# A change to a kernel

A Trainium2 kernel in Tile. Each change is traced through the code before it is run; then its result is given, and at the end why.

## The inputs

From the reference program:

~~~python
D_MODEL = 1024
BATCH = 1
SEQ = 256
DEPTH = 2
MEM_LEN = 256
MLA_HEADS = 8
MLA_NOPE_DIM = 64
MLA_ROPE_DIM = 32
MLA_V_DIM = 64
Q_LORA_RANK = 384
KV_LORA_RANK = 256
ROPE_THETA = 10000.0
DIL_HEADS = 8
DIL_HEAD_DIM = 64
DIL_PATTERNS = ((128, 1), (512, 4), (2048, 16))
N_BUCKETS = 32
MAX_DISTANCE = 2048
X_HEADS = 4
X_HEAD_DIM = D_MODEL // X_HEADS
D_FF = 4 * D_MODEL
Q_BLOCK = 128
EPS = 1e-6
MLA_WIDTH = MLA_HEADS * MLA_V_DIM
DIL_WIDTH = DIL_HEADS * DIL_HEAD_DIM
MIX_WIDTH = MLA_WIDTH + DIL_WIDTH
MLA_QK_DIM = MLA_NOPE_DIM + MLA_ROPE_DIM
IN_WIDTH = Q_LORA_RANK + KV_LORA_RANK + MLA_ROPE_DIM + 3 * DIL_WIDTH
DEPTH_2 = 1
D_MIX = D_MODEL
HEAD_DIM = 64
SG_WIDTH = D_MIX // 2
SG_GROUPS = SG_WIDTH // HEAD_DIM
SG_CHUNK = 128
NSA_WIDTH = D_MIX - SG_WIDTH
NSA_HEADS = NSA_WIDTH // HEAD_DIM
NSA_KV_HEADS = 2
NSA_GROUP = NSA_HEADS // NSA_KV_HEADS
KV_WIDTH = NSA_KV_HEADS * HEAD_DIM
N_BRANCH = 3
CMP_BLOCK = 32
CMP_STRIDE = 16
CMP_HIDDEN = 256
SLC_BLOCK = 64
def setup_inputs(seed=0):
    out = dict(first_inputs(seed))
    for name, value in second_inputs(seed + 1).items():
        if name != "x":
            out[name + "_2"] = value
    return out
def setup_inputs(seed=0):
    import zlib
    import numpy as np
    out = dict(_drawn_inputs(seed))
    spreads = {}
    factors = {'norm_mix_g_2': 2.695,
     'sg_ln_g_2': 8.0,
     'sg_ln_b_2': 8.0,
     'sg_b_2': 2.82,
     'q_norm_g_2': 8.0,
     'k_norm_g_2': 8.0,
     'cmp_b1_2': 8.0,
     'cmp_b2_2': 8.0,
     'mix_out_g_2': 3.217,
     'norm_mem_g_2': 8.0,
     'mem_kv_norm_g_2': 8.0,
     'mem_q_norm_g_2': 8.0,
     'mem_k_norm_g_2': 8.0,
     'norm_ffn_g_2': 7.173}
    for name, (base, spread) in spreads.items():
        noise = np.random.default_rng([zlib.crc32(name.encode()), seed]).standard_normal(out[name].shape)
        drawn = base * np.exp(spread * noise) if base else spread * noise
        out[name] = __import__('jax').numpy.asarray(drawn.astype(out[name].dtype))
    for name, factor in factors.items():
        out[name] = (out[name] * factor).astype(out[name].dtype)
    return out
~~~

## The kernel

This version passes the check below. Parts that the changes do not touch are left out, as marked.

~~~python
import math
from contextlib import ExitStack
import numpy as np
import concourse.bass as bass
import concourse.tile as tile
from concourse import bacc, mybir
from concourse.bass_utils import run_bass_kernel_spmd
F32 = mybir.dt.float32
F32R = mybir.dt.float32r
BF16 = mybir.dt.bfloat16
I32 = mybir.dt.int32
AF = mybir.ActivationFunctionType
ALU = mybir.AluOpType
AX = mybir.AxisListType.X
PSUM = bass.MemoryType.PSUM
DRAM = bass.MemoryType.DRAM
D = 1024
T = 256
EPS = 1e-6
NEG = -1.0e30
TWO_PI = 2.0 * math.pi
C1 = 6.28125
C2 = float(np.float32(round((TWO_PI - C1) * 2.0 ** 22) / 2.0 ** 22))
C3 = float(np.float32(TWO_PI - C1 - C2))
MAGIC = 12582912.0
PI_LO = float(np.nextafter(np.float32(math.pi), np.float32(0)))
IDENT, TRI, CM, VALID, BLK, ROPE, ONES, NCOL = 0, 128, 256, 286, 288, 296, 300, 301
# ... lines 28 to 57 left out
def body(nc, tc, I, out, ctx, dbg=None):
    def pool(name, bufs=1, space=None):
        kw = {} if space is None else {"space": space}
        return ctx.enter_context(tc.tile_pool(name=name, bufs=bufs, **kw))
# ... lines 62 to 70 left out
    memp = pool("memp", 1)
    psp = pool("psp", 1, PSUM)
    drp = pool("drp", 1, DRAM)
    def ps(shape, tag="ps"):
        return psp.tile(shape, F32, tag=tag, name=tag, bufs=4 if tag == "ps" else 2)
    def sm(n, f=False):
        if f:
            return smp.tile([128, n], F32, tag="smf", name="smf", bufs=4)
        return smp.tile([128, n], F32, tag="sm", name="sm")
    def smd():
        return smp.tile([128, 16], F32, tag="den", name="den", bufs=8)
    def sc(shape, f=False):
        if f:
            return scp.tile(shape, F32, tag="scf", name="scf", bufs=2)
        return scp.tile(shape, F32, tag="sc", name="sc")
    def s8(shape, dt=F32, nm="s8"):
        return s8p.tile(shape, dt, tag="s8", name=nm)
    V, A, G, PE = nc.vector, nc.scalar, nc.gpsimd, nc.tensor
    cm = const.tile([128, NCOL], F32, name="cm")
    x = [const.tile([128, D], F32, name=f"x{t}") for t in range(2)]
    junk = const.tile([128, 512], BF16, name="junk")
    mhalf = const.tile([128, 16], F32, name="mhalf")
    epst = const.tile([128, 16], F32, name="epst")
    idb = const.tile([128, 128], BF16, name="idb")
    trib = const.tile([128, 128], BF16, name="trib")
    gT1 = const.tile([128, 74], F32, name="gT1")
    gT2 = const.tile([128, 90], F32, name="gT2")
    ones1 = const.tile([1, 128], F32, name="ones1")
    gatep = [const.tile([128, 2, 8, 3], F32, name="gate")]
    ident = cm[:, IDENT:IDENT + 128]
    def load_w(src, m, n, g=None):
        raw = rawp.tile([128, 1024], F32, tag="raw", name="raw")
        hl = whlp.tile([128, 2, 1024], F32R, tag="whl", name="whl")
# ... lines 104 to 116 left out
        return hi, lo
    def wsrc(w, k0, m, c0, n):
        return w[k0 * 128:(k0 + m) * 128, c0:c0 + n].rearrange("(m p) n -> p m n", p=128)
    def mm3(o, sh, sl, mh, ml, start, stop):
        PE.matmul(o, sh, mh, start=start, stop=False, skip_group_check=True)
        PE.matmul(o, sh, ml, start=False, stop=False, skip_group_check=True)
        PE.matmul(o, sl, mh, start=False, stop=stop, skip_group_check=True)
    def load_all(w, KT, c0, n, gc=None):
        m = min(KT, 1024 // n)
        res = []
        for k0 in range(0, KT, m):
            mm = min(m, KT - k0)
            hi, lo = load_w(wsrc(w, k0, mm, c0, n), mm, n,
                            None if gc is None else [gc[k0 + i] for i in range(mm)])
            for i in range(mm):
                res.append((hi[:, i], lo[:, i]))
        return res
    def projA(ws, xT, t, cols, tag="ps"):
        banks = [ps([128, n], tag) for _, n in cols]
        KT = len(ws)
        for k, (hi, lo) in enumerate(ws):
            xh, xl = xT[0][:, k, t * 128:t * 128 + 128], xT[1][:, k, t * 128:t * 128 + 128]
            for b, (c, n) in zip(banks, cols):
                mm3(b, xh, xl, hi[:, c:c + n], lo[:, c:c + n], k == 0, k == KT - 1)
        return banks
    def projB(ws, xT, nch, tag="ps", k0=0):
        banks = [ps([128, 2, 256], tag) for _ in range((nch + 1) // 2)]
        KT = len(ws)
        for k, (hi, lo) in enumerate(ws):
            for c in range(nch):
                mm3(banks[c // 2][:, c % 2], hi[:, c * 128:c * 128 + 128], lo[:, c * 128:c * 128 + 128],
                    xT[0][:, k0 + k], xT[1][:, k0 + k], k == 0 and c % 2 == 0, k == KT - 1)
        return banks
    def rsqrt_eps(ms, n=1, f=False, ms2=None):
        a = sm(16, f)
        G.tensor_tensor(out=a[:, :n], in0=ms, in1=epst[:, :n], op=ALU.add)
        if ms2 is not None:
            G.tensor_tensor(out=a[:, :n], in0=a[:, :n], in1=ms2, op=ALU.add)
        r = sm(16, f)
        G.tensor_tensor(out=r[:, :n], in0=a[:, :n], in1=mhalf[:, :n], op=ALU.pow)
        return r
    def split_evac(b, hi, lo):
        A.activation(hi, b, AF.Copy)
        V.tensor_tensor(out=lo, in0=b, in1=hi.bitcast(F32), op=ALU.subtract)
    def transp_split(src, t, dst, k0, nb, tag="tp"):
        for i in range(0, nb, 4):
            n = min(4, nb - i)
            b = ps([128, 4, 128], tag)
            for j in range(n):
                PE.transpose(b[:, j], src[:, (i + j) * 128:(i + j + 1) * 128], ident)
            sl = slice(t * 128, t * 128 + 128)
            split_evac(b[:, :n], dst[0][:, k0 + i:k0 + i + n, sl], dst[1][:, k0 + i:k0 + i + n, sl])
    def pre_norm(xt, t, dst, f=False):
        ms = sm(16, f)
        for i in range(2):
            A.activation(junk[:, :512], xt[:, i * 512:i * 512 + 512], AF.Square, scale=1.0 / 32, accum_out=ms[:, i:i + 1])
        r = rsqrt_eps(ms[:, 0:1], 1, f, ms[:, 1:2])
        xn = sc([128, D], f)
        V.tensor_scalar(xn[:, :512], xt[:, :512], r[:, 0:1], None, ALU.mult)
        V.tensor_scalar(xn[:, 512:], xt[:, 512:], r[:, 0:1], None, ALU.mult)
        transp_split(xn, t, dst, 0, 8, "psf" if f else "tp")
    def new_hT(nm="hT", kt=8):
        h = s8([128, kt, T], F32R, nm)
        l = s8([128, kt, T], F32R, nm)
        return (h, l)
    def post_norm(banks, gb, xt):
        ms = sm(16)
        for i, b in enumerate(banks):
            A.activation(junk[:, :512], b, AF.Square, scale=1.0 / 32, accum_out=ms[:, i:i + 1])
        ag = sc([128, D])
        for i, b in enumerate(banks):
            V.tensor_tensor(out=ag[:, i * 512:i * 512 + 512], in0=b, in1=gb[:, i * 512:i * 512 + 512], op=ALU.mult)
        r = rsqrt_eps(ms[:, 0:1], 1, False, ms[:, 1:2])
        for i in range(2):
            h = slice(i * 512, i * 512 + 512)
            V.scalar_tensor_tensor(xt[:, h], ag[:, h], r[:, 0:1], xt[:, h], ALU.mult, ALU.add)
    def bcast_load(row, n=D):
        g = gbp.tile([128, D], F32, tag="gb", name="gb")
        nc.sync.dma_start(g[:, :n], row.partition_broadcast(128))
        return g
    evac_flip = [0]
    def copy_any(o, i):
        evac_flip[0] ^= 1
        if evac_flip[0]:
            A.activation(o, i, AF.Copy)
        else:
            V.tensor_copy(o, i)
# ... lines 204 to 219 left out
    def softmax_group(s_ops, bias, nh, nk, vf, o_ap, den, final=None):
        st = {}
        nkb = nk // 128
        def s1():
            s = ps([128, nh, nk])
            s_ops(s)
            e = ep.tile([128, 512], F32, tag="e", name="e")
# ... lines 227 to 240 left out
        def s2():
            b = ps([128, 4, 128], "tp")
            for j in range(4):
                PE.transpose(b[:, j], st["e"][:, j * 128:j * 128 + 128], ident)
            eT = etp.tile([128, 4, 128], F32, tag="eT", name="eT")
            copy_any(eT, b)
            for i in range(nh):
                o, first = o_ap(i)
                for kb in range(nkb):
                    PE.matmul(o, eT[:, i * nkb + kb], vf(i, kb), start=first and kb == 0, stop=kb == nkb - 1,
                              skip_group_check=True)
        return s1, s2, final
    def causal_groups(t, qf, kf, vf, bias, finish):
        nk = 128 * (t + 1)
        tq = slice(t * 128, t * 128 + 128)
        cell = {}
        def make(hs, first, last):
            def s_ops(s):
                if first:
                    cell["den"] = smd()
                for i, h in enumerate(hs):
                    PE.matmul(s[:, i], qf(h, tq), kf(h, nk), start=(i == 0), stop=bias is not None,
                              skip_group_check=True)
                    if bias is None:
                        PE.matmul(s[:, i, nk - 128:nk], idb, trib, start=False, stop=True, skip_group_check=True)
            def o_ap(i):
                if first and i == 0:
                    cell["o"] = ps([128, 8, 64])
                return cell["o"][:, hs[i]], first and i == 0
# ... lines 270 to 276 left out
        return [make(hs, n == 0, n == len(hl) - 1) for n, hs in enumerate(hl)]
    def scale_heads(dst, src, r, nh, hd):
        V.tensor_tensor(out=dst.rearrange("p (h d) -> p h d", h=nh), in0=src,
                        in1=r[:, :nh].unsqueeze(2).to_broadcast([128, nh, hd]), op=ALU.mult)
# ... lines 281 to 285 left out
    GI = {}
# ... lines 287 to 292 left out
    G.memset(mhalf, -0.5)
    G.memset(epst, EPS)
    G.memset(ones1, 1.0)
    b = ps([128, 74], "psf")
    PE.transpose(b, g1, ident[:74, :74])
    V.tensor_copy(gT1, b)
    V.tensor_copy(idb, ident)
    V.tensor_copy(trib, cm[:, TRI:TRI + 128])
    memT = [None, None]
    def load_mem(src):
        memT[0] = memp.tile([128, 8, T], F32R, tag="mem_hi", name="mem_hi")
        memT[1] = memp.tile([128, 8, T], F32R, tag="mem_lo", name="mem_lo")
        for t in range(2):
            m = sc([128, D])
            nc.sync.dma_start(m, src[0, t * 128:t * 128 + 128, :])
            pre_norm(m, t, memT, True)
    kT_d = [drp.tile([128, 8, T], F32, name=f"kT_d{l}") for l in range(2)]
    v_d = [drp.tile([128, 2, D], F32, name=f"v_d{l}") for l in range(2)]
    kT2_d = drp.tile([128, 4, T], F32, name="kT2_d")
    v2_d = drp.tile([128, 2, 512], F32, name="v2_d")
    def mem_k(l, half):
        ws = load_all(I["w_xk"][l], 8, half * 512, 512, GI["mem_g", l])
        banks = projB(ws, memT, 4, "psf")
        st = sc([128, 4, T], True)
        for i, b in enumerate(banks):
            copy_any(st[:, 2 * i:2 * i + 2], b)
        nc.sync.dma_start(kT_d[l][:, half * 4:half * 4 + 4], st)
    def mem_v(l, half):
        ws = load_all(I["w_xv"][l], 8, half * 512, 512, GI["mem_g", l])
        st = sc([128, 2, 512], True)
        for t in range(2):
            b, = projA(ws, memT, t, [(0, 512)], "psf")
            copy_any(st[:, t], b)
        nc.sync.dma_start(v_d[l][:, :, half * 512:half * 512 + 512], st)
    def mem2_k():
        ws = load_all(I["w_mkv_2"][0], 8, 0, 512, GI["mem_kv_norm_g_2"])
        banks = [projA(ws, memT, t, [(0, 512)], "psf")[0] for t in range(2)]
        for t in range(2):
            kn = sc([128, 512], True)
            head_norm(banks[t], 4, 128, kn, True)
            bt = ps([128, 4, 128], "psf")
            for j in range(4):
                PE.transpose(bt[:, j], kn[:, j * 128:j * 128 + 128], ident)
            st = sc([128, 4, 128], True)
            A.activation(st, bt, AF.Copy, scale=gqk[:, 3:4])
            nc.sync.dma_start(kT2_d[:, :, t * 128:t * 128 + 128], st)
    def mem2_v():
        ws = load_all(I["w_mkv_2"][0], 8, 512, 512, GI["mem_kv_norm_g_2"])
        st = sc([128, 2, 512], True)
        for t in range(2):
            b, = projA(ws, memT, t, [(0, 512)], "psf")
            copy_any(st[:, t], b)
        nc.sync.dma_start(v2_d, st)
    def head_norm(src, nh, hd, dst, f=False):
        n = nh * hd
        sq = sc([128, n], f)
        A.activation(sq, src, AF.Square, scale=float(hd) ** -0.5)
        ms = sm(16, f)
        V.tensor_reduce(ms[:, :nh], sq.rearrange("p (h d) -> p h d", h=nh), AX, ALU.add)
        r = rsqrt_eps(ms[:, :nh], nh, f)
        scale_heads(dst, src.rearrange("p (h d) -> p h d", h=nh), r, nh, hd)
    Mq = const.tile([128, T], F32, name="Mq")
    ktab = const.tile([128, 2, 64], F32, name="ktab")
    f_d = drp.tile([8, 384], F32, name="f_d")
    def tables():
        tb = sc([128, D], True)
        ta = sc([128, D], True)
        rb, oh, fs = tb[0:33, 0:8], tb[0:33, 8:392], tb[0:8, 400:784]
        G.memset(rb, 1.0)
        nc.scalar.dma_start(rb[0:32], I["rel_bias"])
        nc.scalar.dma_start(oh, I["c_bucket"])
        b = ps([8, 384], "psf")
        PE.matmul(b, rb, oh, start=True, stop=True)
        V.tensor_copy(fs, b)
        nc.scalar.dma_start(f_d, fs)
        pi, a, k = ta[:, 0:T].bitcast(I32), ta[:, T:2 * T], ta[:, 2 * T:3 * T]
        M = ta[:, 3 * T:4 * T]
        nc.scalar.dma_start(pi, I["positions"][0].partition_broadcast(128))
        V.tensor_copy(a, pi)
        V.tensor_scalar(a, a, cm[:, ROPE:ROPE + 1], None, ALU.mult)
        V.tensor_scalar(k, a, 1.0 / TWO_PI, cm[:, ROPE + 1:ROPE + 2], ALU.mult, ALU.add)
        V.tensor_scalar(k, k, MAGIC, None, ALU.add)
        V.tensor_scalar(k, k, -MAGIC, None, ALU.add)
        for c in (C1, C2, C3):
            V.scalar_tensor_tensor(a, k, -c, a, ALU.mult, ALU.add)
        V.tensor_scalar(a, a, cm[:, ROPE + 2:ROPE + 3], None, ALU.add)
        V.tensor_scalar(a, a, PI_LO, -PI_LO, ALU.min, ALU.max)
        A.activation(M, a, AF.Sin)
        V.tensor_scalar(M, M, cm[:, ROPE + 3:ROPE + 4], None, ALU.mult)
        V.tensor_scalar(Mq, M, 96.0 ** -0.5, None, ALU.mult)
        V.memset(Mq[0:64], 96.0 ** -0.5)
        b = ps([128, 2, 128], "psf")
        for t in range(2):
            PE.transpose(b[:, t], M[:, t * 128:t * 128 + 128], ident)
        V.tensor_copy(ktab, b[:, :, 64:128])
    b_d = drp.tile([128, 8, T], F32, name="b_d")
    def bias_table():
        H = s8([128, 8, T], F32, "H")
        J = sc([128, 128], True)
        nc.scalar.dma_start(J, I["c_flip"])
        nc.sync.dma_start(H, bass.AP(f_d.tensor, f_d.offset, [[1, 128], [384, 8], [1, T]]))
        for i in range(4):
            b = ps([128, 2, T], "psf")
            PE.matmul(b, J, H[:, 2 * i:2 * i + 2], start=True, stop=True)
            V.tensor_copy(H[:, 2 * i:2 * i + 2], b)
        nc.sync.dma_start(b_d, H)
    def load_bias():
        Bt = s8([128, 8, T], F32, "Bt")
        nc.sync.dma_start(Bt, b_d)
        return Bt
    def mixer(l, hT):
        w = I["w_in"][l]
        gp = GI["pre_mix_g", l]
        VV = s8([128, 2, D], F32, "VV")
        wv = load_all(w, 8, 1696, 512, gp)
        wc = load_all(w, 8, 0, 672, gp)
        vb, cb = [], []
        for t in range(2):
            vb += projA(wv, hT, t, [(0, 512)], "psf")
            cb.append(projA(wc, hT, t, [(0, 384), (384, 288)]))
        cT = (s8([128, 5, T], F32R, "cT"), s8([128, 5, T], F32R, "cT"))
        kT = s8([128, 8, T], F32, "kT")
        for t in range(2):
# ... lines 416 to 433 left out
            bk = ps([128, 128], "tp")
# ... lines 435 to 439 left out
        for qk in range(2):
            wd = load_all(w, 8, 672 + 512 * qk, 512, gp)
            for i, b in enumerate(projB(wd, hT, 4)):
                if qk == 0:
                    A.activation(qkd[:, 0, 2 * i:2 * i + 2], b, AF.Copy, scale=0.125)
                else:
                    V.tensor_copy(qkd[:, 1, 2 * i:2 * i + 2], b)
        Bt = load_bias()
        oT = new_hT("oT")
        def fin(t, k0):
            def f(o, den):
                rd = sm(16)
                V.reciprocal(rd[:, :8], den[:, :8])
                ob = sc([128, 512])
                scale_heads(ob, o, rd, 8, 64)
                transp_split(ob, t, oT, k0, 4)
            return f
# ... lines 457 to 464 left out
        def latent():
            wq = []
            for k in range(3):
                raw = rawp.tile([128, 8, 96], F32, tag="raw", name="raw")
                nc.sync.dma_start(raw, I["w_uq"][l][k * 128:k * 128 + 128, :].rearrange("p (h c) -> p h c", h=8))
                hl = whlp.tile([128, 2, 8, 128], F32R, tag="whl", name="whl")
# ... lines 471 to 479 left out
            for k in range(2):
                raw = rawp.tile([128, 8, 128], F32, tag="raw", name="raw")
                nc.sync.dma_start(raw, I["w_ukv"][l][k * 128:k * 128 + 128, :].rearrange("p (h c) -> p h c", h=8))
                hl = whlp.tile([128, 2, 2, 8, 64], F32R, tag="whl", name="whl")
                g = GI["kv_norm_g", l][k]
                for j in range(2):
                    A.activation(hl[:, 0, j], raw[:, :, j * 64:j * 64 + 64], AF.Copy, scale=g)
                    V.scalar_tensor_tensor(hl[:, 1, j], raw[:, :, j * 64:j * 64 + 64], g, hl[:, 0, j].bitcast(F32),
                                           ALU.mult, ALU.subtract)
                wkv.append([[hl[:, i, j].rearrange("p h c -> p (h c)") for i in range(2)] for j in range(2)])
            qT = s8([128, 8, T], F32, "qT")
            for i in range(4):
                b, = projB([(h_[:, i * 256:], l_[:, i * 256:]) for h_, l_ in wq], cT, 2, "psf")
                V.tensor_tensor(out=qT[:, 2 * i:2 * i + 2], in0=b, in1=Mq.unsqueeze(1).to_broadcast([128, 2, T]),
                                op=ALU.mult)
            for i in range(2):
                b, = projB([(w_[0][0][:, i * 256:], w_[0][1][:, i * 256:]) for w_ in wkv], cT, 2, "psf", k0=3)
                for c in range(2):
                    h = 2 * (2 * i + c)
                    copy_any(kT[0:64, h], b[0:64, c])
                    copy_any(kT[0:64, h + 1], b[64:128, c])
            cTv = (cT[0][:, 3:5], cT[1][:, 3:5])
            for t in range(2):
                b, = projA([w_[1] for w_ in wkv], cTv, t, [(0, 512)], "psf")
                copy_any(VV[:, t, 0:512], b)
            mla["qT"] = qT
        for t in range(2):
# ... lines 507 to 509 left out
        return oT
    def out_post(oT, w, gname, l):
        gb = bcast_load(I[gname][l])
        ws = load_all(w, 8, 0, D)
        banks = [projA(ws, oT, t, [(0, 512), (512, 512)]) for t in range(2)]
        return post_pre(banks, gb)
    def post_pre(banks, gb, last=False):
        hT = None if last else new_hT()
        for t in range(2):
            post_norm(banks[t], gb, x[t])
            if not last:
                pre_norm(x[t], t, hT)
        return hT
    def cross(l, hT):
        ws = load_all(I["w_xq"][l], 8, 0, D, GI["pre_xattn_g", l])
        kT = s8([128, 8, T], F32, "xkT")
        nc.sync.dma_start(kT, kT_d[l])
        vv = s8([128, 2, D], F32, "xv")
        nc.sync.dma_start(vv, v_d[l])
        qT = s8([128, 8, T], F32, "qT")
        qb = [projA(ws, hT, t, [(0, 512), (512, 512)]) for t in range(2)]
        for t in range(2):
            qs = sc([128, D])
            A.activation(qs[:, :512], qb[t][0], AF.Copy, scale=1.0 / 16)
            V.tensor_scalar(qs[:, 512:], qb[t][1], 1.0 / 16, None, ALU.mult)
            for i in range(2):
                bt = ps([128, 4, 128], "tp")
                for j in range(4):
                    PE.transpose(bt[:, j], qs[:, (4 * i + j) * 128:(4 * i + j) * 128 + 128], ident)
                copy_any(qT[:, 4 * i:4 * i + 4, t * 128:t * 128 + 128], bt)
        return mem_attention(2, 256, qT, kT, lambda h, kb: vv[:, kb, h * 256:h * 256 + 256])
    def mem_attention(nkt, hd, qT, kT, vf):
        oT = new_hT("oT", 4 * hd // 128)
# ... lines 543 to 546 left out
            def s_ops(s):
                cell["den"] = smd()
                for i in range(2):
                    for k in range(nkt):
                        c = (2 * hp + i) * nkt + k
                        PE.matmul(s[:, i], qT[:, c, tq], kT[:, c], start=(i == 0 and k == 0), stop=k == nkt - 1,
                                  skip_group_check=True)
            def o_ap(i):
                if i == 0:
                    cell["o"] = ps([128, 2, hd])
                return cell["o"][:, i], i == 0
            def final():
                rd = sm(16)
                V.reciprocal(rd[:, :2], cell["den"][:, :2])
                ob = sc([128, 2 * hd])
                scale_heads(ob, cell["o"], rd, 2, hd)
                transp_split(ob, t, oT, 2 * hp * hd // 128, 2 * hd // 128)
# ... lines 564 to 567 left out
    def mlp(hT, w_up, w_down, g):
        NG = 8
        def square(b, hi, lo, tp=None):
            r = etp.tile([128, 4, 128], F32, tag="eT", name="relu")
            A.activation(r, b.rearrange("p (a c) -> p a c", a=4) if len(b.shape) == 2 else b.rearrange(
                "p a (u c) -> p (a u) c", c=128), AF.Relu)
            V.tensor_tensor(out=r, in0=r, in1=r, op=ALU.mult)
            if tp is not None:
                for j in range(4):
                    PE.transpose(tp[:, j], r[:, j], ident)
                r = tp
            split_evac(r, hi, lo)
        def up(j):
            ws = load_all(w_up, 8, j * 512, 512, g)
            banks = projB(ws, hT, 4, "tp" if j % 2 == 0 else "psf")
            mid = s8([128, 2, 4, T], F32R, "mid")
            for i, b in enumerate(banks):
                square(b, *(mid[:, n, 2 * i:2 * i + 2].rearrange("p a (u c) -> p (a u) c", c=128) for n in range(2)))
            return mid
        def up01():
            ws = [load_all(w_up, 8, j * 512, 512, g) for j in range(2)]
            mid = [s8([128, 2, 4, T], F32R, "mid") for j in range(2)]
            for t in range(2):
                tq = slice(t * 128, t * 128 + 128)
                bk = [projA(ws[j], hT, t, [(0, 512)], "psf" if t == 0 else "ps")[0] for j in range(2)]
                for j in range(2):
                    square(bk[j], mid[j][:, 0, :, tq], mid[j][:, 1, :, tq], ps([128, 4, 128], "tp"))
            return mid
        acc = [None, None]
        def down(j, mid):
            if j == 0:
                for t in range(2):
# ... lines 600 to 617 left out
    gqk = const.tile([128, 4], F32, name="gqk")
    def gains2():
        g2 = sc([90, 128], True)
        r0 = 0
        for nm in ("norm_mix_g_2", "mix_out_g_2", "norm_mem_g_2", "mem_kv_norm_g_2", "norm_ffn_g_2"):
            src = I[nm][0]
            src = src.rearrange("b (k p) -> (b k) p", p=128) if nm == "mix_out_g_2" else src.rearrange(
                "(k p) -> k p", p=128)
            nc.sync.dma_start(g2[r0:r0 + 8], src)
            GI[nm] = [gT2[:, r0 + k:r0 + k + 1] for k in range(8)]
            r0 += 8
        nc.sync.dma_start(g2[40:44], I["cmp_b1_2"][0].rearrange("a (k p) -> (a k) p", p=128))
        nc.sync.dma_start(g2[44:45], I["mem_q_norm_g_2"])
        nc.sync.dma_start(g2[45:46], I["mem_k_norm_g_2"])
        for h in range(2):
            nc.sync.dma_start(g2[46:47, h * 64:h * 64 + 64], I["q_norm_g_2"])
            nc.sync.dma_start(g2[47:50, h * 64:h * 64 + 64], I["k_norm_g_2"][0])
        nc.sync.dma_start(g2[50:58], I["sg_b_2"][0])
        nc.sync.dma_start(g2[58:90], I["cmp_pos_2"][0].rearrange("a (k i) d -> (a k) (i d)", i=2))
        b = ps([128, 90], "psf")
        PE.transpose(b, g2, ident[:90, :90])
        V.tensor_copy(gT2, b)
        V.tensor_scalar(gqk[:, 0:3], gT2[:, 47:50], gT2[:, 46:47], 0.125, ALU.mult, ALU.mult)
        V.tensor_scalar(gqk[:, 3:4], gT2[:, 45:46], gT2[:, 44:45], 128.0 ** -0.5, ALU.mult, ALU.mult)
    def add_res(banks, last=False):
        hT = None if last else new_hT()
        for t in range(2):
            for i, b in enumerate(banks[t]):
                sl = slice(i * 512, i * 512 + 512)
                V.tensor_tensor(out=x[t][:, sl], in0=b, in1=x[t][:, sl], op=ALU.add)
                if last:
                    nc.sync.dma_start(out[0, t * 128:t * 128 + 128, sl], x[t][:, sl])
            if not last:
                pre_norm(x[t], t, hT)
        return hT
    def rms_T(src, t, dst, k0):
        ms = sm(16)
        A.activation(junk[:, :512], src, AF.Square, scale=512.0 ** -0.5, accum_out=ms[:, 0:1])
        r = rsqrt_eps(ms[:, 0:1])
        n = sc([128, 512])
        V.tensor_scalar(n, src, r[:, 0:1], None, ALU.mult)
        transp_split(n, t, dst, k0, 4)
    def mixer2(hT):
        w = I["w_in_2"][0]
        gp = GI["norm_mix_g_2"]
        oT = new_hT("oT")
        wuv = [load_all(w, 8, i * 512, 512, gp) for i in (1, 0)]
        uvb = [[projA(wuv[i], hT, t, [(0, 512)])[0] for i in range(2)] for t in range(2)]
        wq = load_all(w, 8, 1024, 512, gp)
        qb = [projA(wq, hT, t, [(0, 512)], "psf")[0] for t in range(2)]
        lng = bcast_load(I["sg_ln_g_2"][0], 512)
        nc.sync.dma_start(lng[:, 512:], I["sg_ln_b_2"][0].partition_broadcast(128))
        uv = s8([128, 2, 2, 512], F32, "uv")
# ... lines 671 to 702 left out
        for t in range(2):
            qn = sc([128, 512])
            head_norm(qb[t], 8, 64, qn)
            bt = ps([128, 4, 128], "psf")
            for j in range(4):
                PE.transpose(bt[:, j], qn[:, j * 128:j * 128 + 128], ident)
            copy_any(qT[:, :, t * 128:t * 128 + 128], bt)
        for t in range(2):
# ... lines 711 to 723 left out
            bt = ps([128, 4, 128], "tp")
# ... lines 725 to 736 left out
        nc.sync.dma_start(sw, I["sg_w_2"][0].rearrange("g t s -> t g s"))
        G.affine_select(sw, sw, [[0, 8], [-1, 128]], ALU.is_ge, 0.0, base=0, channel_multiplier=1)
        for i in range(2):
            bt = ps([128, 4, 128], "psf")
            for j in range(4):
                PE.transpose(bt[:, j], sw[:, 4 * i + j], ident)
            copy_any(wT[:, 4 * i:4 * i + 4], bt)
        for t in range(2):
# ... lines 745 to 753 left out
        nx = s8([128, 2, 1024], F32, "nx")
        nsa = nx[:, 0].rearrange("p (t c) -> p t c", t=2)
        X = nx[:, 1].rearrange("p (a h k n) -> p a h k n", a=2, h=2, k=16)
        bt = ps([128, 4, 128], "psf")
        for j in range(4):
            PE.transpose(bt[:, j], cs[:, j * 128:j * 128 + 128], ident)
        for kd in range(2):
            for h in range(2):
# ... lines 762 to 766 left out
        def fin(t, br):
            def f(o, den):
                rd = sm(16)
                V.reciprocal(rd[:, :8], den[:, :8])
                V.tensor_tensor(out=rd[:, :8], in0=rd[:, :8], in1=gate[:, t, :, br], op=ALU.mult)
                if br == 1:
                    scale_heads(nsa[:, t], o, rd, 8, 64)
                else:
                    tmp = sc([128, 512])
                    scale_heads(tmp, o, rd, 8, 64)
                    V.tensor_tensor(out=nsa[:, t], in0=nsa[:, t], in1=tmp, op=ALU.add)
            return f
# ... lines 779 to 787 left out
        nc.sync.dma_start(w2, I["cmp_w2_2"][0].rearrange("a (k p) d -> p a k d", p=128))
        b2 = smp.tile([1, 128], F32, tag="b2", name="b2", bufs=1)
        nc.sync.dma_start(b2, I["cmp_b2_2"][0:1].rearrange("o a d -> o (a d)"))
        hb = ps([128, 2, 2, 2, 15], "psf")
        hc = sc([128, 2, 2, 2, 15], True)
        for kd in range(2):
            for q4 in range(4):
                raw = rawp.tile([128, 4, 256], F32, tag="raw", name="raw")
# ... lines 796 to 801 left out
        for kd in range(2):
            for hf in range(2):
                A.activation(hc[:, kd, hf], hb[:, kd, hf], AF.Gelu_apprx_tanh, bias=gT2[:, 40 + 2 * kd + hf:41 + 2 * kd + hf])
        kcb = ps([30, 64], "psf")
        for hf in range(2):
            PE.matmul(kcb, hc[:, 0, hf].rearrange("p h n -> p (h n)"), w2[:, 0, hf], start=hf == 0, stop=False,
                      skip_group_check=True)
        PE.matmul(kcb, ones1[0:1, 0:30], b2[:, 0:64], start=False, stop=True, skip_group_check=True)
        tp = sc([128, 1024])
# ... lines 811 to 813 left out
        A.activation(sq, kcb, AF.Square, scale=0.125, accum_out=ms[0:30, 0:1])
# ... lines 815 to 817 left out
        G.tensor_tensor(out=r[0:30, 0:1], in0=a[0:30, 0:1], in1=mhalf[0:30, 0:1], op=ALU.pow)
        for i in range(2):
            V.tensor_scalar(kc[:, i * 64:i * 64 + 64], kcb, r[0:30, 0:1], None, ALU.mult)
        bt = ps([128, 30], "psf")
        PE.transpose(bt, kc, ident[:30, :30])
        A.activation(kcT, bt, AF.Copy, scale=gqk[:, 0:1])
        vr = tp[:, 256:512].rearrange("p (k h g n) -> p k h g n", k=2, h=2, g=4)
        G.memset(vr, 0.0)
        for hf in range(2):
            for h in range(2):
                G.tensor_copy(vr[:, hf, h, :, 0:15], hc[:, 1, hf, h].unsqueeze(1).to_broadcast([128, 4, 15]))
        vcb = ps([128, 64], "psf")
        for hf in range(2):
            PE.matmul(vcb, vr[:, hf].rearrange("p h g n -> p (h g n)"), w2[:, 1, hf], start=hf == 0, stop=False,
                      skip_group_check=True)
        PE.matmul(vcb, ones1[0:1, 0:128], b2[:, 64:128], start=False, stop=True, skip_group_check=True)
# ... lines 834 to 836 left out
        for t in range(2):
# ... lines 838 to 840 left out
            e15 = e3[:, :, 0:15]
            G.memset(es[:, 0:128], 0.0)
            for j in range(2):
                sb = ps([128, 4, 15], "psf")
                for i in range(4):
                    PE.matmul(sb[:, i], qT[64 * j:64 * j + 64, i, tq], kcT[64 * j:64 * j + 64, (i // 2) * 15:(i // 2) * 15 + 15],
                              start=i == 0, stop=True, skip_group_check=True)
                V.tensor_tensor(out=e15[:, j:8:2], in0=sb,
# ... lines 849 to 856 left out
            V.scalar_tensor_tensor(dn[:, :8], dn[:, :8], cm[:, VALID + t:VALID + t + 1], gate[:, t, :, 0], ALU.mult,
                                   ALU.mult)
            V.tensor_tensor(out=e15, in0=e15, in1=dn[:, :8].unsqueeze(2).to_broadcast([128, 8, 15]), op=ALU.mult)
            bt = ps([128, 128], "psf")
            PE.transpose(bt, es[:, 0:128], ident)
            V.tensor_copy(es[:, 128:256], bt)
            ob = ps([128, 512], "psf")
            PE.matmul(ob, es[:, 128:256], tp[:, 512:1024], start=True, stop=True)
            V.tensor_tensor(out=nsa[:, t], in0=ob, in1=nsa[:, t], op=ALU.add)
            rms_T(nsa[:, t], t, oT, 4)
        return oT
    def cross2(hT):
        ws = load_all(I["w_mq_2"][0], 8, 0, 512, GI["norm_mem_g_2"])
# ... lines 870 to 875 left out
        qb = [projA(ws, hT, t, [(0, 512)])[0] for t in range(2)]
# ... lines 877 to 879 left out
            bt = ps([128, 4, 128], "tp")
# ... lines 881 to 884 left out
    def projA2(w, KT, xT, g=None):
        ws = load_all(w, KT, 0, D, g)
        return [projA(ws, xT, t, [(0, 512), (512, 512)]) for t in range(2)]
    hT = new_hT()
    for t in range(2):
        pre_norm(x[t], t, hT)
    tables()
    load_mem(I["mem"])
    fills = [lambda f=f, l=l, h=h: f(l, h) for l in range(2) for f in (mem_k, mem_v) for h in range(2)]
    fills += [lambda: (load_mem(I["mem_2"]), mem2_k()), mem2_v]
    def fill(n):
        for _ in range(min(n, len(fills))):
            fills.pop(0)()
    NL = 2 if dbg is None else dbg["layers"]
    if NL == 0:
        del fills[:8]
        gains2()
        fill(2)
    fill(1)
    bias_table()
    fill(1)
    for l in range(min(NL, 2)):
        oT = mixer(l, hT)
        fill(2)
        hT = out_post(oT, I["w_mix_out"][l], "post_mix_g", l)
        oT = cross(l, hT)
        fill(1 if l == 0 else 0)
        hT = out_post(oT, I["w_xo"][l], "post_xattn_g", l)
        gb = bcast_load(I["post_mlp_g"][l])
        fill(1 if l == 0 else 0)
# ... lines 915 to 917 left out
        hT = post_pre(acc, gb, l + 1 == NL and dbg is not None)
# ... lines 919 to 922 left out
    oT = mixer2(hT)
# ... lines 924 to 927 left out
    hT = add_res(projA2(I["w_out_2"][0], 8, oT, GI["mix_out_g_2"]))
    oT = cross2(hT)
    hT = add_res(projA2(I["w_mo_2"][0], 4, oT))
    acc = mlp(hT, I["w_ff1_2"][0], I["w_ff2_2"][0], GI["norm_ffn_g_2"])
    add_res(acc, True)
def kernel(**inputs):
# ... lines 934 to 936 left out
    args = {
        k: nc.dram_tensor(f"in_{k}_dram", v.shape, mybir.dt.from_np(v.dtype), kind="ExternalInput").ap()
        for k, v in arrays.items()
    }
    out = nc.dram_tensor("out_0_dram", [1, T, D], F32, kind="ExternalOutput").ap()
# ... lines 942 to 947 left out
~~~

## The check

Each version is built for the chip and then run in the instruction-level simulator with its race detector on. The run must end, and the outputs must be finite and agree with the reference within bounds. A version can fail by a data race, a semaphore race, a deadlock, NaN or inf, wrong values, a read of memory that it has not written, or a refusal by the build. The simulator fills memory that was never written with NaN and refuses most reads of bytes that still belong to an earlier tile. Tile gives a tile its slot at its first write; tiles of one tag take their slots in the order in which the code first writes them, while other ready work may be reordered; a deadlock over slots is found when the kernel is built. The race detector takes semaphore waits and drains, with what follows from them, as order. Queue order serves between TensorE's matmuls and transposes, except in the row-tile case below; on another engine it does not order a compute instruction's write after an earlier compute instruction's read, whatever the distance. It also counts as data races, when nothing orders them, two engines on one PSUM bank and 32-partition quadrant, reads included; two matmuls from different row tiles of one tiling mode into one bank and quadrant; and two Pool instructions in which different Q7 cores both read or both write the same 16 partitions, the cores being counted from each operand's start partition. A wait on an engine's compute instruction covers its earlier compute instructions. Most reads of SBUF or PSUM bytes last written under another tensor's name are refused, padding included.

## Change 1, to the kernel above

~~~diff
--- before.py
+++ after.py
@@ -72,7 +72,7 @@
     psp = pool("psp", 1, PSUM)
     drp = pool("drp", 1, DRAM)
     def ps(shape, tag="ps"):
-        return psp.tile(shape, F32, tag=tag, name=tag, bufs=4 if tag == "ps" else 2)
+        return psp.tile(shape, F32, tag=tag, name=tag, bufs={"ps": 4, "tp": 2}.get(tag, 1))
     def sm(n, f=False):
         if f:
             return smp.tile([128, n], F32, tag="smf", name="smf", bufs=4)
@@ -140,7 +140,7 @@
                 mm3(b, xh, xl, hi[:, c:c + n], lo[:, c:c + n], k == 0, k == KT - 1)
         return banks
     def projB(ws, xT, nch, tag="ps", k0=0):
-        banks = [ps([128, 2, 256], tag) for _ in range((nch + 1) // 2)]
+        banks = [ps([128, 2, 256], tag if tag != "pf" else f"pf{i % 2}") for i in range((nch + 1) // 2)]
         KT = len(ws)
         for k, (hi, lo) in enumerate(ws):
             for c in range(nch):
@@ -174,7 +174,7 @@
         xn = sc([128, D], f)
         V.tensor_scalar(xn[:, :512], xt[:, :512], r[:, 0:1], None, ALU.mult)
         V.tensor_scalar(xn[:, 512:], xt[:, 512:], r[:, 0:1], None, ALU.mult)
-        transp_split(xn, t, dst, 0, 8, "psf" if f else "tp")
+        transp_split(xn, t, dst, 0, 8, "pf0" if f else "tp")
     def new_hT(nm="hT", kt=8):
         h = s8([128, kt, T], F32R, nm)
         l = s8([128, kt, T], F32R, nm)
@@ -293,7 +293,7 @@
     G.memset(mhalf, -0.5)
     G.memset(epst, EPS)
     G.memset(ones1, 1.0)
-    b = ps([128, 74], "psf")
+    b = ps([128, 74], "pf0")
     PE.transpose(b, g1, ident[:74, :74])
     V.tensor_copy(gT1, b)
     V.tensor_copy(idb, ident)
@@ -312,35 +312,40 @@
     v2_d = drp.tile([128, 2, 512], F32, name="v2_d")
     def mem_k(l, half):
         ws = load_all(I["w_xk"][l], 8, half * 512, 512, GI["mem_g", l])
-        banks = projB(ws, memT, 4, "psf")
         st = sc([128, 4, T], True)
-        for i, b in enumerate(banks):
+        for i in range(2):
+            b, = projB([(h_[:, i * 256:], l_[:, i * 256:]) for h_, l_ in ws], memT, 2, "pf0")
             copy_any(st[:, 2 * i:2 * i + 2], b)
         nc.sync.dma_start(kT_d[l][:, half * 4:half * 4 + 4], st)
     def mem_v(l, half):
         ws = load_all(I["w_xv"][l], 8, half * 512, 512, GI["mem_g", l])
         st = sc([128, 2, 512], True)
         for t in range(2):
-            b, = projA(ws, memT, t, [(0, 512)], "psf")
+            b, = projA(ws, memT, t, [(0, 512)], "pf0")
             copy_any(st[:, t], b)
         nc.sync.dma_start(v_d[l][:, :, half * 512:half * 512 + 512], st)
     def mem2_k():
         ws = load_all(I["w_mkv_2"][0], 8, 0, 512, GI["mem_kv_norm_g_2"])
-        banks = [projA(ws, memT, t, [(0, 512)], "psf")[0] for t in range(2)]
-        for t in range(2):
-            kn = sc([128, 512], True)
-            head_norm(banks[t], 4, 128, kn, True)
-            bt = ps([128, 4, 128], "psf")
+        kn = [None, None]
+        def turn(t):
+            bt = ps([128, 4, 128], "pf0")
             for j in range(4):
-                PE.transpose(bt[:, j], kn[:, j * 128:j * 128 + 128], ident)
+                PE.transpose(bt[:, j], kn[t][:, j * 128:j * 128 + 128], ident)
             st = sc([128, 4, 128], True)
             A.activation(st, bt, AF.Copy, scale=gqk[:, 3:4])
             nc.sync.dma_start(kT2_d[:, :, t * 128:t * 128 + 128], st)
+        for t in range(2):
+            b, = projA(ws, memT, t, [(0, 512)], "pf0")
+            if t:
+                turn(0)
+            kn[t] = sc([128, 512], True)
+            head_norm(b, 4, 128, kn[t], True)
+        turn(1)
     def mem2_v():
         ws = load_all(I["w_mkv_2"][0], 8, 512, 512, GI["mem_kv_norm_g_2"])
         st = sc([128, 2, 512], True)
         for t in range(2):
-            b, = projA(ws, memT, t, [(0, 512)], "psf")
+            b, = projA(ws, memT, t, [(0, 512)], "pf0")
             copy_any(st[:, t], b)
         nc.sync.dma_start(v2_d, st)
     def head_norm(src, nh, hd, dst, f=False):
@@ -361,7 +366,7 @@
         G.memset(rb, 1.0)
         nc.scalar.dma_start(rb[0:32], I["rel_bias"])
         nc.scalar.dma_start(oh, I["c_bucket"])
-        b = ps([8, 384], "psf")
+        b = ps([8, 384], "pf1")
         PE.matmul(b, rb, oh, start=True, stop=True)
         V.tensor_copy(fs, b)
         nc.scalar.dma_start(f_d, fs)
@@ -381,7 +386,7 @@
         V.tensor_scalar(M, M, cm[:, ROPE + 3:ROPE + 4], None, ALU.mult)
         V.tensor_scalar(Mq, M, 96.0 ** -0.5, None, ALU.mult)
         V.memset(Mq[0:64], 96.0 ** -0.5)
-        b = ps([128, 2, 128], "psf")
+        b = ps([128, 2, 128], "pf1")
         for t in range(2):
             PE.transpose(b[:, t], M[:, t * 128:t * 128 + 128], ident)
         V.tensor_copy(ktab, b[:, :, 64:128])
@@ -392,7 +397,7 @@
         nc.scalar.dma_start(J, I["c_flip"])
         nc.sync.dma_start(H, bass.AP(f_d.tensor, f_d.offset, [[1, 128], [384, 8], [1, T]]))
         for i in range(4):
-            b = ps([128, 2, T], "psf")
+            b = ps([128, 2, T], f"pf{i % 2}")
             PE.matmul(b, J, H[:, 2 * i:2 * i + 2], start=True, stop=True)
             V.tensor_copy(H[:, 2 * i:2 * i + 2], b)
         nc.sync.dma_start(b_d, H)
@@ -400,7 +405,7 @@
         Bt = s8([128, 8, T], F32, "Bt")
         nc.sync.dma_start(Bt, b_d)
         return Bt
-    def mixer(l, hT):
+    def mixer(l, hT, mid=None):
         w = I["w_in"][l]
         gp = GI["pre_mix_g", l]
         VV = s8([128, 2, D], F32, "VV")
@@ -408,7 +413,7 @@
         wc = load_all(w, 8, 0, 672, gp)
         vb, cb = [], []
         for t in range(2):
-            vb += projA(wv, hT, t, [(0, 512)], "psf")
+            vb += projA(wv, hT, t, [(0, 512)], f"pf{t}")
             cb.append(projA(wc, hT, t, [(0, 384), (384, 288)]))
         cT = (s8([128, 5, T], F32R, "cT"), s8([128, 5, T], F32R, "cT"))
         kT = s8([128, 8, T], F32, "kT")
@@ -444,6 +449,8 @@
                     A.activation(qkd[:, 0, 2 * i:2 * i + 2], b, AF.Copy, scale=0.125)
                 else:
                     V.tensor_copy(qkd[:, 1, 2 * i:2 * i + 2], b)
+        if mid is not None:
+            mid()
         Bt = load_bias()
         oT = new_hT("oT")
         def fin(t, k0):
@@ -489,18 +496,18 @@
                 wkv.append([[hl[:, i, j].rearrange("p h c -> p (h c)") for i in range(2)] for j in range(2)])
             qT = s8([128, 8, T], F32, "qT")
             for i in range(4):
-                b, = projB([(h_[:, i * 256:], l_[:, i * 256:]) for h_, l_ in wq], cT, 2, "psf")
+                b, = projB([(h_[:, i * 256:], l_[:, i * 256:]) for h_, l_ in wq], cT, 2, "pf1")
                 V.tensor_tensor(out=qT[:, 2 * i:2 * i + 2], in0=b, in1=Mq.unsqueeze(1).to_broadcast([128, 2, T]),
                                 op=ALU.mult)
             for i in range(2):
-                b, = projB([(w_[0][0][:, i * 256:], w_[0][1][:, i * 256:]) for w_ in wkv], cT, 2, "psf", k0=3)
+                b, = projB([(w_[0][0][:, i * 256:], w_[0][1][:, i * 256:]) for w_ in wkv], cT, 2, "pf1", k0=3)
                 for c in range(2):
                     h = 2 * (2 * i + c)
                     copy_any(kT[0:64, h], b[0:64, c])
                     copy_any(kT[0:64, h + 1], b[64:128, c])
             cTv = (cT[0][:, 3:5], cT[1][:, 3:5])
             for t in range(2):
-                b, = projA([w_[1] for w_ in wkv], cTv, t, [(0, 512)], "psf")
+                b, = projA([w_[1] for w_ in wkv], cTv, t, [(0, 512)], "pf1")
                 copy_any(VV[:, t, 0:512], b)
             mla["qT"] = qT
         for t in range(2):
@@ -579,7 +586,7 @@
             split_evac(r, hi, lo)
         def up(j):
             ws = load_all(w_up, 8, j * 512, 512, g)
-            banks = projB(ws, hT, 4, "tp" if j % 2 == 0 else "psf")
+            banks = projB(ws, hT, 4, "tp" if j % 2 == 0 else "pf")
             mid = s8([128, 2, 4, T], F32R, "mid")
             for i, b in enumerate(banks):
                 square(b, *(mid[:, n, 2 * i:2 * i + 2].rearrange("p a (u c) -> p (a u) c", c=128) for n in range(2)))
@@ -589,7 +596,7 @@
             mid = [s8([128, 2, 4, T], F32R, "mid") for j in range(2)]
             for t in range(2):
                 tq = slice(t * 128, t * 128 + 128)
-                bk = [projA(ws[j], hT, t, [(0, 512)], "psf" if t == 0 else "ps")[0] for j in range(2)]
+                bk = [projA(ws[j], hT, t, [(0, 512)], f"pf{j}" if t == 0 else "ps")[0] for j in range(2)]
                 for j in range(2):
                     square(bk[j], mid[j][:, 0, :, tq], mid[j][:, 1, :, tq], ps([128, 4, 128], "tp"))
             return mid
@@ -634,7 +641,7 @@
             nc.sync.dma_start(g2[47:50, h * 64:h * 64 + 64], I["k_norm_g_2"][0])
         nc.sync.dma_start(g2[50:58], I["sg_b_2"][0])
         nc.sync.dma_start(g2[58:90], I["cmp_pos_2"][0].rearrange("a (k i) d -> (a k) (i d)", i=2))
-        b = ps([128, 90], "psf")
+        b = ps([128, 90], "pf0")
         PE.transpose(b, g2, ident[:90, :90])
         V.tensor_copy(gT2, b)
         V.tensor_scalar(gqk[:, 0:3], gT2[:, 47:50], gT2[:, 46:47], 0.125, ALU.mult, ALU.mult)
@@ -664,7 +671,7 @@
         wuv = [load_all(w, 8, i * 512, 512, gp) for i in (1, 0)]
         uvb = [[projA(wuv[i], hT, t, [(0, 512)])[0] for i in range(2)] for t in range(2)]
         wq = load_all(w, 8, 1024, 512, gp)
-        qb = [projA(wq, hT, t, [(0, 512)], "psf")[0] for t in range(2)]
+        qb = [projA(wq, hT, t, [(0, 512)], f"pf{t}")[0] for t in range(2)]
         lng = bcast_load(I["sg_ln_g_2"][0], 512)
         nc.sync.dma_start(lng[:, 512:], I["sg_ln_b_2"][0].partition_broadcast(128))
         uv = s8([128, 2, 2, 512], F32, "uv")
@@ -703,7 +710,7 @@
         for t in range(2):
             qn = sc([128, 512])
             head_norm(qb[t], 8, 64, qn)
-            bt = ps([128, 4, 128], "psf")
+            bt = ps([128, 4, 128], "pf1")
             for j in range(4):
                 PE.transpose(bt[:, j], qn[:, j * 128:j * 128 + 128], ident)
             copy_any(qT[:, :, t * 128:t * 128 + 128], bt)
@@ -737,7 +744,7 @@
         nc.sync.dma_start(sw, I["sg_w_2"][0].rearrange("g t s -> t g s"))
         G.affine_select(sw, sw, [[0, 8], [-1, 128]], ALU.is_ge, 0.0, base=0, channel_multiplier=1)
         for i in range(2):
-            bt = ps([128, 4, 128], "psf")
+            bt = ps([128, 4, 128], "pf1")
             for j in range(4):
                 PE.transpose(bt[:, j], sw[:, 4 * i + j], ident)
             copy_any(wT[:, 4 * i:4 * i + 4], bt)
@@ -754,7 +761,7 @@
         nx = s8([128, 2, 1024], F32, "nx")
         nsa = nx[:, 0].rearrange("p (t c) -> p t c", t=2)
         X = nx[:, 1].rearrange("p (a h k n) -> p a h k n", a=2, h=2, k=16)
-        bt = ps([128, 4, 128], "psf")
+        bt = ps([128, 4, 128], "pf1")
         for j in range(4):
             PE.transpose(bt[:, j], cs[:, j * 128:j * 128 + 128], ident)
         for kd in range(2):
@@ -788,7 +795,7 @@
         nc.sync.dma_start(w2, I["cmp_w2_2"][0].rearrange("a (k p) d -> p a k d", p=128))
         b2 = smp.tile([1, 128], F32, tag="b2", name="b2", bufs=1)
         nc.sync.dma_start(b2, I["cmp_b2_2"][0:1].rearrange("o a d -> o (a d)"))
-        hb = ps([128, 2, 2, 2, 15], "psf")
+        hb = ps([128, 2, 2, 2, 15], "pf1")
         hc = sc([128, 2, 2, 2, 15], True)
         for kd in range(2):
             for q4 in range(4):
@@ -802,7 +809,7 @@
         for kd in range(2):
             for hf in range(2):
                 A.activation(hc[:, kd, hf], hb[:, kd, hf], AF.Gelu_apprx_tanh, bias=gT2[:, 40 + 2 * kd + hf:41 + 2 * kd + hf])
-        kcb = ps([30, 64], "psf")
+        kcb = ps([30, 64], "pf1")
         for hf in range(2):
             PE.matmul(kcb, hc[:, 0, hf].rearrange("p h n -> p (h n)"), w2[:, 0, hf], start=hf == 0, stop=False,
                       skip_group_check=True)
@@ -818,7 +825,7 @@
         G.tensor_tensor(out=r[0:30, 0:1], in0=a[0:30, 0:1], in1=mhalf[0:30, 0:1], op=ALU.pow)
         for i in range(2):
             V.tensor_scalar(kc[:, i * 64:i * 64 + 64], kcb, r[0:30, 0:1], None, ALU.mult)
-        bt = ps([128, 30], "psf")
+        bt = ps([128, 30], "pf1")
         PE.transpose(bt, kc, ident[:30, :30])
         A.activation(kcT, bt, AF.Copy, scale=gqk[:, 0:1])
         vr = tp[:, 256:512].rearrange("p (k h g n) -> p k h g n", k=2, h=2, g=4)
@@ -826,7 +833,7 @@
         for hf in range(2):
             for h in range(2):
                 G.tensor_copy(vr[:, hf, h, :, 0:15], hc[:, 1, hf, h].unsqueeze(1).to_broadcast([128, 4, 15]))
-        vcb = ps([128, 64], "psf")
+        vcb = ps([128, 64], "pf1")
         for hf in range(2):
             PE.matmul(vcb, vr[:, hf].rearrange("p h g n -> p (h g n)"), w2[:, 1, hf], start=hf == 0, stop=False,
                       skip_group_check=True)
@@ -841,7 +848,7 @@
             e15 = e3[:, :, 0:15]
             G.memset(es[:, 0:128], 0.0)
             for j in range(2):
-                sb = ps([128, 4, 15], "psf")
+                sb = ps([128, 4, 15], "pf1")
                 for i in range(4):
                     PE.matmul(sb[:, i], qT[64 * j:64 * j + 64, i, tq], kcT[64 * j:64 * j + 64, (i // 2) * 15:(i // 2) * 15 + 15],
                               start=i == 0, stop=True, skip_group_check=True)
@@ -857,10 +864,10 @@
             V.scalar_tensor_tensor(dn[:, :8], dn[:, :8], cm[:, VALID + t:VALID + t + 1], gate[:, t, :, 0], ALU.mult,
                                    ALU.mult)
             V.tensor_tensor(out=e15, in0=e15, in1=dn[:, :8].unsqueeze(2).to_broadcast([128, 8, 15]), op=ALU.mult)
-            bt = ps([128, 128], "psf")
+            bt = ps([128, 128], "pf1")
             PE.transpose(bt, es[:, 0:128], ident)
             V.tensor_copy(es[:, 128:256], bt)
-            ob = ps([128, 512], "psf")
+            ob = ps([128, 512], "pf1")
             PE.matmul(ob, es[:, 128:256], tp[:, 512:1024], start=True, stop=True)
             V.tensor_tensor(out=nsa[:, t], in0=ob, in1=nsa[:, t], op=ALU.add)
             rms_T(nsa[:, t], t, oT, 4)
@@ -889,9 +896,11 @@
     for t in range(2):
         pre_norm(x[t], t, hT)
     tables()
-    load_mem(I["mem"])
+    def first():
+        bias_table()
+        load_mem(I["mem"])
     fills = [lambda f=f, l=l, h=h: f(l, h) for l in range(2) for f in (mem_k, mem_v) for h in range(2)]
-    fills += [lambda: (load_mem(I["mem_2"]), mem2_k()), mem2_v]
+    fills += [mem2_k, mem2_v]
     def fill(n):
         for _ in range(min(n, len(fills))):
             fills.pop(0)()
@@ -899,15 +908,14 @@
     if NL == 0:
         del fills[:8]
         gains2()
-        fill(2)
-    fill(1)
-    bias_table()
-    fill(1)
+        load_mem(I["mem_2"])
     for l in range(min(NL, 2)):
-        oT = mixer(l, hT)
-        fill(2)
+        oT = mixer(l, hT, first if l == 0 else None)
+        fill(4 if l == 0 else 2)
         hT = out_post(oT, I["w_mix_out"][l], "post_mix_g", l)
         oT = cross(l, hT)
+        if l == 1:
+            load_mem(I["mem_2"])
         fill(1 if l == 0 else 0)
         hT = out_post(oT, I["w_xo"][l], "post_xattn_g", l)
         gb = bcast_load(I["post_mlp_g"][l])
~~~

### Trace

1. The diff, in order.
 - `ps`: bufs become ps 4, tp 2, any other tag 1; "psf" (2) gives way to "pf0" and "pf1".
 - `projB`: tag "pf" alternates pf0 and pf1 by bank.
 - `pre_norm` with f set: pf0. Gain transpose (gT1): pf0.
 - `mem_k`: two projB calls of 2 chunks each on pf0. `mem_v`, `mem2_v`: pf0.
 - `mem2_k`: rebuilt around `turn(t)`; everything on pf0; scf tiles `kn`, `sq`, `st`.
 - `tables`: pf1. `bias_table`: pf0/pf1 by `i % 2`.
 - `mixer`: new `mid` callback before `load_bias`; vb on pf0, pf1; latent on pf1.
 - `up`, `up01`: "pf" and `f"pf{j}"`. gains2: pf0.
 - `mixer2`: qb on pf0, pf1; later tiles on pf1.
 - Driver: `bias_table` and the first `load_mem` move into `first`; the second moves out of the fill list, after cross of layer 1; fill counts change.

2. PSUM space. ps 4 + tp 2 + pf0 1 + pf1 1 = 8 tiles of at most 2 KiB, each padded to one bank. The Trainium skill's PSUM page gives 8 banks per partition, so the total fits exactly. Would a surviving "psf" make a ninth? No printed line keeps one; the left-out lines cannot be judged. Closed on the printed lines.

3. `projB` with "pf". For nch=4, banks are i=0 → pf0 and i=1 → pf1, two distinct tags, so both may be open during the k loop. Other callers pass "pf0" or "pf1" with nch=2, one bank. No call asks for two single-slot banks of one tag at once.

4. `mem_k`. `h_[:, i * 256:]` on a 512-column operand gives columns 0..511 for i=0 and 256..511 for i=1; `hi[:, c * 128:c * 128 + 128]` with c in 0,1 covers 0..255, then 256..511. Output goes to `st[:, 2 * i:2 * i + 2]`, so chunks 0..3 are in order. The second projB waits for the first copy_any, which precedes it. `start` is k == 0 and c == 0, once per bank, as accumulation needs. Closed.

5. Fill order. The list is 0–3 for layer 0 (k0, k1, v0, v1), 4–7 for layer 1, 8 `mem2_k`, 9 `mem2_v`. `fill(4 if l == 0 else 2)` after mixer(0) writes all of `kT_d[0]` and `v_d[0]` before cross(0) reads them. The two fill(1) calls in layer 0 do 4 and 5; fill(2) after mixer(1) does 6 and 7, before cross(1). Then `if l == 1: load_mem(I["mem_2"])` rebinds memT after all eight users are traced. mem_hi and mem_lo (1 slot) wait for fills 6 and 7, which depend on nothing later. Closed.

6. `first` inside mixer(0). `b_d` is written by `bias_table` before `load_bias` reads it; `f_d` was written by `tables`. Does H block an s8 slot? H is released by the DMA to b_d, which needs no later tile; the s8 count is not printed. The first bank, pf0, was held by vb[0], whose reads belong to left-out lines ahead of this point. No cycle is visible. The memory is loaded there too, before fill(4).

7. `mixer2` qb. qb[0] holds pf0 and qb[1] holds pf1. At t=0 `bt = ps([128, 4, 128], "pf1")` must wait for qb[1], which is read only at t=1 by `head_norm(qb[t], 8, 64, qn)`. Is that a cycle? head_norm(qb[1]) first-writes only "sc" and "sm" tiles. The sc order is sq0, qn0, sq1, qn1, and none of these writes needs bt. With two sc slots qn0 holds one; sq1 takes the other and frees it after tensor_reduce, then qn1 takes it. Being ready work, it can run ahead of the transposes, and qb[1] is released. No printed edge closes a loop here, given at least two sc slots.

8. Of the remaining pf1 tiles in mixer2, hb is read by the Gelu before kcb is written; kcb by the Square activation and the two tensor_scalars before bt; sb, ob and the other bt tiles each have their reader before the next pf1 write, except that the readers of vcb and of the bt of cs are in left-out lines. Closed on the printed lines, those two apart. In `up01`, bk for t=0 uses pf0 and pf1, each read by `square` with its own tp bank; closed.

9. `mem2_k`, run by hand. scf has `bufs=2`; pf0 has one slot. In program order:
 - t=0: projA writes b0 (pf0). head_norm writes sq0 (scf), then kn0 (scf) by scale_heads; both read b0, which is then released.
 - t=1: `b, = projA(ws, memT, t, [(0, 512)], "pf0")` writes b1, which now holds pf0.
 - `if t: turn(0)`: `bt = ps([128, 4, 128], "pf0")` is first written by the transposes of kn0. Then `st = sc([128, 4, 128], True)` is first written by `A.activation(st, bt, AF.Copy, scale=gqk[:, 3:4])`.
 - Only then `head_norm(b, 4, 128, kn[t], True)`: sq1 (scf) from b1, later kn1 (scf) from b1.

10. Can the scheduler escape as in step 7? bt needs pf0, and so needs b1's release. b1's release needs both its readers: `A.activation(sq, src, AF.Square, ...)` into sq1 and scale_heads into kn1. First writes in tag scf keep code order: sq0, kn0, st0, sq1, kn1. So sq1 cannot be first written until st0 is. st0 is written from bt.

11. The chain closes: bt waits for b1's release; b1's release waits for sq1; sq1 waits behind st0 in tag scf; st0 waits for bt. Could another resource break it? A free scf slot does not help: sq0 is dead after the tensor_reduce, so a slot exists, but it is due to st0 first. More work ahead of the block frees nothing, since b1 itself holds the only pf0 slot. The difference from step 7 is that here the evacuation target `st` shares its tag with the head_norm scratch.

12. Did the old code have this? It held both banks in "psf" with two slots, and for t=0 bt took the bank of banks[0] after head_norm(banks[0]). banks[1] stayed in the other slot and was not needed to be freed before st0. The cycle is thus new, from one slot and the moved `turn(0)`.

13. Is mem2_k reached? It stands in `fills` at index 8 and is the only printed writer of `kT2_d`. The printed fills with NL=2 use eight entries, so the calls that pop the last two are in left-out lines. Nothing printed removes them in the normal path.

14. Weighing. Banks, fill order and memory reload close on printed lines, and so does mixer2 apart from two pf1 readers in left-out lines. Step 11 gives a slot cycle on every schedule that keeps the first-write order of a tag. It would be met while the kernel is built, before any simulated access. The forecast is a deadlock over the pf0 bank and the scf tag in `mem2_k`.

Verdict before the run: it deadlocks (chance of passing: 6 in 100).

### Result

The version deadlocked.

~~~text
DeadlockException: Deadlock detected!
Tile pf0_9356 (needed by I-9357, InstMatmult from kernel.py::333) is waiting for a slot of tag 'pf0' (without tag= or offset=, a tile's tag is its name) of pool 'psp' (bufs=1); all of that tag's slots are held by pf0_9331.
Tile whl_9912 (needed by I-9914, InstActivation from kernel.py::109) is waiting for a slot of tag 'whl' (without tag= or offset=, a tile's tag is its name) of pool 'whl' (bufs=7); all of that tag's slots are held by whl_9383, whl_9390, whl_9397, whl_9404, whl_9897, whl_9902, whl_9907.
Tile raw_10045 (needed by I-10047, InstDMACopy from kernel.py::105) is waiting for a slot of tag 'raw' (without tag= or offset=, a tile's tag is its name) of pool 'raw' (bufs=4); all of that tag's slots are held by raw_10024, raw_10031, raw_10038, raw_9911.
If the tiles on a line above must be live at the same time, raise bufs= for their tag or give some of them another tag.
  line 950, in kernel: with tile.TileContext(nc) as tc:
~~~

## Trying a fix

Step 11's cycle is what the message reports. `pf0_9356` is `bt` in `turn(0)`; `pf0_9331`, 24 matmuls and one tile earlier, is b1. I-9357 is its first transpose. The whl and raw lines queue behind. `head_norm` of b1 must precede `turn(0)`.

~~~diff
--- before.py
+++ after.py
@@ -337,8 +337,7 @@
         for t in range(2):
             b, = projA(ws, memT, t, [(0, 512)], "pf0")
-            if t:
-                turn(0)
             kn[t] = sc([128, 512], True)
             head_norm(b, 4, 128, kn[t], True)
+        turn(0)
         turn(1)
     def mem2_v():
~~~

Tag pf0 now runs b0, b1, bt0, bt1, and scf runs sq0, kn0, sq1, kn1, st0, st1. With two scf slots, kn1 takes the slot of sq1 after the reduce, and st0 that of kn0 after its transposes. Each wait points backwards, and no space is added. The remaining risk is a second cycle or a race in code that the first deadlock hid, some of it in left-out lines. Chance of passing: 86 in 100.

The patched version passed the check.

The pass confirms the cycle and clears the rest of the change under the check; the patched version was not run on a chip. The patch cures the fault and keeps the second `projA` ahead of `turn(0)`, giving up only the placing of `turn(0)` before the second `head_norm`. "must precede" is too strong: `turn(0)` could also come before the second `projA`. That the whl and raw lines queue behind rests partly on left-out lines.

## Why change 1 failed

The deciding rule comes from the check's description: Tile gives a tile its slot at its first write, and tiles of one tag are first written in code order. A free scf slot therefore does not help a later tile of that tag. Before the change, "psf" had two slots, and all of `banks` was projected before the loop, so `bt` for t=0 needed only the release of `banks[0]`, whose `head_norm` stood ahead of it.

On a chip. The build stops while the instructions are being ordered, so no program exists and nothing reaches a chip.

The trace in hindsight. The forecast was right, and by the real cause; steps 9 to 11 decided it. One sentence of step 3 is false: not every other caller of `projB` passes "pf0" or "pf1" with nch=2, for `projB(wd, hT, 4)` in `mixer` takes two banks of "ps" and `up` takes two of "tp" for even `j`. Those tags have four and two slots, so the step's conclusion stands. The last sentence of step 12 is false in part: the single slot alone makes the cycle. The old order already had the t=0 transposes after both projections and before the second `head_norm`, so with one slot it would have closed the same cycle.

The recount holds: 4 + 2 + 1 + 1 = 8 banks, and the printed fills of 4, 1, 1 and 2 take eight entries.

Step 7 rested on a condition ("given at least two sc slots"), and steps 2, 6, 8 and 13 on left-out lines. The message, which names a tile of `mem2_k`, settles step 13's doubt. The patched version keeps the other tag changes, the `mixer2` order and the fill order, so its pass settles the rest under the check.

To carry over. When a tag loses slots, check for each of its tiles that all its readers can run before the later tile that needs its slot is first written, counting the code order of first writes in the tags those readers write to.
